# A change to a kernel

A Trainium2 kernel in raw Bass. Each change is traced through the code before it is run; then its result is given, and at the end why.

## The inputs

From the reference program:

~~~python
D_MODEL = 1024
BATCH = 1
SEQ = 1024
DEPTH = 2
DEC_BATCH = 1
DEC_SEQ = 32
PAST_LEN = 512
CHUNK = 64
Q_BLOCK = 128
D_HEAD = 64
H_A = (D_MODEL // 2) // D_HEAD
B_WIDTH = D_MODEL // 2
G_B = 4
B_CHUNK = 128
H_C = (D_MODEL // 2) // D_HEAD
KV_C = max(1, H_C // 4)
H_IDX = 4
D_IDX = 64
TOPK_MAX = 256
D_D = D_MODEL // 2
CONV_W = 3
D_FF = 4 * D_MODEL
N_EVEN = (DEPTH + 1) // 2
N_ODD = DEPTH // 2
EPS = 1e-6
NEG = -1e30
EVEN_SPLITS = (H_A * D_HEAD, H_A * D_HEAD, H_A * D_HEAD, B_WIDTH, B_WIDTH)
ODD_SPLITS = (H_C * D_HEAD, KV_C * D_HEAD, KV_C * D_HEAD, H_IDX * D_IDX, D_IDX, H_IDX, D_D, D_D, D_D)
EVEN_IN = sum(EVEN_SPLITS)
ODD_IN = sum(ODD_SPLITS)
MIX_OUT = H_A * D_HEAD + B_WIDTH
kernel_name = 'hybrid_streaming_encoder_step'
_drawn_inputs = setup_inputs
def setup_inputs(seed: int = 0) -> dict:
    key = jax.random.key(seed)
    ks = iter(jax.random.split(key, 32))
    def nrm(shape, scale=1.0):
        return jax.random.normal(next(ks), shape, jnp.float32) * scale
    def gain(shape):
        return 1.0 + 0.05 * nrm(shape)
    return {
        'x_prompt': nrm((BATCH, SEQ, D_MODEL)),
        'x_sample': nrm((DEC_BATCH, DEC_SEQ, D_MODEL)),
        'cache_a_k': nrm((N_EVEN, DEC_BATCH, PAST_LEN, H_A, D_HEAD)),
        'cache_a_v': nrm((N_EVEN, DEC_BATCH, PAST_LEN, H_A, D_HEAD)),
        'cache_c_k': nrm((N_ODD, DEC_BATCH, PAST_LEN, KV_C, D_HEAD)),
        'cache_c_v': nrm((N_ODD, DEC_BATCH, PAST_LEN, KV_C, D_HEAD)),
        'cache_c_kidx': nrm((N_ODD, DEC_BATCH, PAST_LEN, D_IDX)),
        'state_d_conv': nrm((N_ODD, DEC_BATCH, CONV_W - 1, D_D)),
        'norm_mix_g': gain((DEPTH, D_MODEL)),
        'norm_ffn_g': gain((DEPTH, D_MODEL)),
        'w_in_even': nrm((N_EVEN, D_MODEL, EVEN_IN), D_MODEL ** -0.5),
        'gq_a': gain((N_EVEN, D_HEAD)),
        'gk_a': gain((N_EVEN, D_HEAD)),
        'g_b': gain((N_EVEN, B_WIDTH)),
        'ws_b': nrm((N_EVEN, G_B, B_CHUNK, B_CHUNK), B_CHUNK ** -0.5),
        'bs_b': gain((N_EVEN, G_B, B_CHUNK)),
        'w_out_even': nrm((N_EVEN, MIX_OUT, D_MODEL), MIX_OUT ** -0.5),
        'w_in_odd': nrm((N_ODD, D_MODEL, ODD_IN), D_MODEL ** -0.5),
        'gq_c': gain((N_ODD, D_HEAD)),
        'gk_c': gain((N_ODD, D_HEAD)),
        'conv_w_d': nrm((N_ODD, CONV_W, D_D), CONV_W ** -0.5),
        'w_out_odd': nrm((N_ODD, MIX_OUT, D_MODEL), MIX_OUT ** -0.5),
        'w_ffn1': nrm((DEPTH, D_MODEL, D_FF), D_MODEL ** -0.5),
        'w_ffn2': nrm((DEPTH, D_FF, D_MODEL), D_FF ** -0.5),
    }
def setup_inputs(seed=0):
    import zlib
    import numpy as np
    out = dict(_drawn_inputs(seed))
    spreads = {}
    factors = {'gq_a': 4.208, 'gq_c': 8.0}
    for name, (base, spread) in spreads.items():
        noise = np.random.default_rng([zlib.crc32(name.encode()), seed]).standard_normal(out[name].shape)
        drawn = base * np.exp(spread * noise) if base else spread * noise
        out[name] = __import__('jax').numpy.asarray(drawn.astype(out[name].dtype))
    for name, factor in factors.items():
        out[name] = (out[name] * factor).astype(out[name].dtype)
    return out
~~~

## The kernel

This version passes the check below. Parts that the changes do not touch are left out, as marked.

~~~python
from contextlib import ExitStack
import concourse.bass as bass
from concourse import mybir
F32 = mybir.dt.float32
F32R = mybir.dt.float32r
BF16 = mybir.dt.bfloat16
I32 = mybir.dt.int32
ALU = mybir.AluOpType
ACT = mybir.ActivationFunctionType
P = 128
D = 1024
KT = D // P
TP, TS = 1024, 32
NT = TP + TS
NTT = 9
NCH, CH = 3, NT // 3
FF = 4096
PAST = 512
PT = PAST // P
HD = 64
NH = 8
# ... lines 22 to 27 stand in the diff
EQ, EK, EV, EU, EVB = 0, 4, 8, 12, 16
OQ, OK, OV, OKI, OB, OC, OH = 0, 4, 5, 8, 9, 13, 17
NZ = 21
ODD_UNITS = [(768, 256), (1024, 68), (0, 256), (256, 256), (512, 256),
             (1092, 256), (1348, 256), (1604, 256), (1860, 256), (2116, 256), (2372, 256)]
U_EIN, U_EOUT, U_F0, U_OIN, U_OOUT, U_F1 = 0, 10, 14, 46, 57, 61
J_N0 = 0
J_EIN = 1
E_UNITS = [0, 2, 4, 7, 9, 11, 13, 16, 22, 25]
E_COLS = [2048, 2304, 1536, 1792, 0, 256, 512, 768, 1024, 1280]
E_SVB, E_SQ, E_RQ, E_SK, E_RK = 6, 15, 18, 24, 27
J_EOUT = J_EIN + 31
J_F0 = J_EOUT + 8
J_N2 = J_F0 + 160
J_OI = J_N2 + 1
J_OIN = J_OI + 3
J_OS = J_OIN + 16
J_OR = J_OIN + 20
J_OOUT = J_OR + 5
J_F1 = J_OOUT + 8
NCHUNK = FF // 256
TOPK = 256
TOPK_S = (PAST + TS) // 4
SCORE0 = [0, 0, 0] + [sum(P * (b + 1) for b in range(2, n)) for n in range(3, 9)]
SC_S = sum(P * (b + 1) for b in range(2, 8))
def tok(i):
    return i * P, (P if i < 8 else TS)
def build_encoder(nc, dram):
    ctx = ExitStack()
    with ctx:
# ... lines 58 to 60 left out
        def sem(name):
            return ctx.enter_context(nc.semaphore(name))
        ZB = NT * 4
# ... lines 64 to 68 left out
        Z = at("Z", o_z, [P, NZ, NT])
        xT = at("xT", o_z, [P, KT, NT])
        hid = at("hid", o_h + 4 * ZB, [P, 2, 2, 2, NT], F32R)
        hnf = at("hnf", o_z + KT * ZB, [P, 4, NT])
        rbuf = at("rbuf", o_h + 12 * ZB, [P, 2, NT])
        hz = at("hz", o_z + KT * ZB, [P, 6, 2, NT], F32R)
        sqt = at("sqt", o_z + 20 * ZB, [P, NT])
        h = at("h", o_h, [P, KT, 2, NT], F32R)
        sq = at("sq", o_h, [P, KT, NT])
# ... lines 78 to 80 left out
        rstd = at("rstd", o_e, [P, NT])
# ... lines 82 to 86 left out
        wi = at("wi", o_f + 1824, [P, NTT, 4])
        bs_ = at("bs_", o_f + 1984, [P, 8, 8])
# ... lines 89 to 94 left out
        r_k = at("r_k", o_e + 5760, [P, NT])
# ... lines 96 to 101 left out
        pair = [at(f"pair{i}", o, [P, 2, QC]) for i, o in enumerate((o_e + 13952, o_z + 20 * ZB, o_e + 5760))]
        zs = [abuf2[:, 0, :], abuf2[:, 1, :], abuf2[:, 2, :], abuf[:, 8, :], pair[0][:, 0, :], pair[0][:, 1, :]]
        sp = [pair[1][:, 0, :], pair[1][:, 1, :], pair[2][:, 0, :], pair[2][:, 1, :]]
        tri_r, ctri_r, ident_r, dneg_r = (at(n, o_e + 11904 + 512 * i, [P, P], F32R)
                                          for i, n in enumerate(("tri_r", "ctri_r", "ident_r", "dneg_r")))
        qpa = at("qpa", o_z + EV * ZB, [P, 2, 2, NT])
# ... lines 108 to 117 left out
        score = at("score", o_e, [P, SC_S + PAST + TS])
        PS = ctx.enter_context(nc.psum_tensor("PS", [P, 8, 512], F32))
        def psz(j):
            s = 3 * (j % 2)
            return PS[:, s:s + 3, 0:CH]
        def tri3(a):
            return a.rearrange("p (c n) -> p c n", c=NCH)
        spill = nc.dram_tensor("x_spill", [P, KT * NT], F32).ap()
# ... lines 126 to 128 left out
        job_done = sem("job_done")
        set_free = [sem("set_free0"), sem("set_free1")]
# ... lines 131 to 157 left out
        class Chain:
            def __init__(self, eng, s):
                self.eng, self.s, self.n, self.loop = eng, s, 0, 0
            def link(self, ins):
                self.mark(ins)
                self.sync()
            def mark(self, ins):
                self.n += 1
                ins.then_inc(self.s, 1)
            def sync(self):
                self.eng.wait_ge(self.s, self.n + self.loop)
            def begin(self, i, per):
                self.loop, self.first, self.per = i * per, self.n, per
            def end(self, times):
                assert self.n == self.first + self.per
                self.n, self.loop = self.first + self.per * times, 0
        def evacuated(eng, j, dj2=0):
            eng.wait_ge(set_free[j % 2], j // 2 + 1 + dj2)
        def out_start(eng, dst, src, **kw):
            eng.dma_start(dst, src, **kw).then_inc(out_dma, 16)
# ... lines 178 to 186 left out
        def gemm_tile(pe, j, slot, nk, wcol, wstep, m, rhs, dj2=0, blk=None):
            if j >= 2:
                pe.wait_ge(set_free[j % 2], j // 2 + dj2)
            out = psz(j)
            for k in range(nk):
                if blk is not None:
                    tile_ready(pe, blk, k)
                for n, (a, b) in enumerate(((0, 0), (0, 1), (1, 0))):
# ... lines 195 to 198 left out
            mm.then_inc(job_done, 1)
        def ffn_h(k, b):
            return hz[:, k, b, :] if k < 6 else h[:, k - 6, b, :]
        def gemm_in_unit(pe, u, j, widths=(P, P), du=0, dj2=0, blk=None, rhs=lambda k, b: h[:, k, b, :]):
            pe.wait_ge(w_split, u + 1 + du)
            for t, m in enumerate(widths):
                gemm_tile(pe, j + t, u % 2, KT, t * P, 256, m, rhs, dj2,
                          blk if t == 0 else None)
        def pe_ffn(pe, u0, j0, blkh, c0, times):
# ... lines 208 to 214 left out
            pe.matmul(PS[:, 6, 0:TS], ones[:, :], rstd[:, TP:NT], start=True, stop=True).then_inc(ss_done, 1)
# ... lines 216 to 225 left out
            with pe.Fori(0, 7) as i:
# ... lines 227 to 230 left out
        def act_ffn(act, ch, j0, c0, times):
            for i, (b, c, n) in enumerate(((6, 0, 512), (7, 512, 512), (6, TP, TS))):
                act.wait_ge(ss_done, 3 * (times - 1) + i + 1)
                act.activation(rstd[:, c:c + n], PS[:, b, 0:n], ACT.Sqrt, bias=eps[:, 0:1],
                               scale=1.0 / D).then_inc(rt_done, 1)
            def up(c, dj2=0, dt=0):
                j = j0 if c == 0 else j0 + 2 + 10 * (c - 1)
                for t in range(2):
# ... lines 239 to 243 left out
                    act.activation(hid[:, c % 2, t, 0, :], x, ACT.Copy).then_inc(hhi_done, 1)
            up(0)
            with act.Fori(0, 7) as i:
# ... lines 247 to 249 left out
        def dve_ffn(dve, ch, j0, c0, times):
            dve.wait_ge(rt_done, 3 * times)
            ch.link(dve.reciprocal(rstd[:, :], rstd[:, :]))
            def up(c, dj2=0, dj=0, dt=0):
                j = j0 if c == 0 else j0 + 2 + 10 * (c - 1)
                for t in range(2):
                    n = c0 + 2 * c + t
                    dve.wait_ge(job_done, j + t + 1 + dj)
                    dve.scalar_tensor_tensor(tri3(rbuf[:, t, :]), psz(j + t), 0.0, tri3(rstd[:, :]), ALU.max,
                                             ALU.mult).then_inc(set_free[(j + t) % 2], 1)
                    dve.wait_ge(hhi_done, n + 1 + dt)
                    dve.tensor_tensor(hid[:, c % 2, t, 1, :], rbuf[:, t, :], hid[:, c % 2, t, 0, :].bitcast(F32),
                                      ALU.subtract).then_inc(hid_ready, 1)
            def down(c, dj2=0, dj=0):
                j = j0 + 2 + 10 * c + (2 if c < 15 else 0)
                for m in range(KT):
                    dve.wait_ge(job_done, j + m + 1 + dj)
                    dve.tensor_tensor(tri3(xT[:, m, :]), psz(j + m), tri3(xT[:, m, :]),
                                      ALU.add).then_inc(set_free[(j + m) % 2], 1)
            up(0)
            with dve.Fori(0, 7) as i:
# ... lines 271 to 284 left out
        def act_pre_ffn(act, n):
            for k in range(KT):
# ... lines 287 to 293 left out
                if k == 6:
                    act.wait_ge(job_done, {1: J_F0, 3: J_F1}[n])
                g = GAIN[n] + k
                act.activation(ffn_h(k, 0), xT[:, k, :], ACT.Copy, scale=gv[:, g:g + 1]).then_inc(hi_done, 1)
        def dve_pre_ffn(dve, n, j0):
            dve.wait_ge(x_back, 16 * (n // 2 + 1))
            for k in range(KT):
                dve.wait_ge(job_done, j0 + k + 1)
                dve.tensor_tensor(tri3(xT[:, k, :]), psz(j0 + k), tri3(xT[:, k, :]),
                                  ALU.add).then_inc(set_free[(j0 + k) % 2], 1)
                g = GAIN[n] + k
                dve.wait_ge(hi_done, 8 * NBLK[n] + k + 1)
                dve.scalar_tensor_tensor(ffn_h(k, 1), xT[:, k, :], gv[:, g:g + 1], ffn_h(k, 0).bitcast(F32),
                                         ALU.mult, ALU.subtract).then_inc(h_ready, 1)
                dve.wait_ge(sq_done, 8 * (n - 1) + k + 1)
                if k >= 1:
                    if k >= 2:
                        dve.wait_ge(ss_add, 7 * (n // 2) + k - 1)
                    dve.tensor_tensor(rstd[:, :], rstd[:, :], sqt[:, :], ALU.add).then_inc(ss_add, 1)
# ... lines 313 to 315 left out
        def act_x_sums(act):
            act.wait_ge(xss_set, 1)
            for i in range(NTT):
                m = tok(i)[1]
                act.wait_ge(x_in[i], 16)
                act.activation(xsq[0:m, i, :], xtok[0:m, i, :], ACT.Square,
                               accum_out=xss[0:m, 0, i:i + 1]).then_inc(xss_done, 1)
            act.wait_ge(xss_done, NTT)
            act.activation(xss[:, 1, :], xss[:, 0, :], ACT.Sqrt, bias=eps[:, 0:1], scale=1.0 / D).then_inc(xss_done, 1)
        def dve_x_diag(dve, ch):
            dve.wait_ge(xss_done, NTT + 1)
            ch.link(dve.reciprocal(xss[:, 0, :], xss[:, 1, :]))
            for i in range(NTT):
                dve.tensor_scalar(diag[:, i, :], ident[:, :], xss[:, 0, i:i + 1], None, ALU.mult).then_inc(xd_done, 1)
        def pe_x_spread(pe):
            pe.wait_ge(xd_done, NTT)
            d = diag[:, :, :].rearrange("p i n -> p (i n)")
            for c in range(NCH):
                mm = pe.matmul(psz(J_N0)[:, c, :], ones[:, :], d[:, c * CH:(c + 1) * CH], start=True, stop=True)
            mm.then_inc(job_done, 1)
        def act_norm(act, n):
            j = NJOB[n]
            if n == 0:
                act.wait_ge(xT_ready, NTT)
                act.dma_start(spill, xT[:, :, :].rearrange("p k n -> p (k n)")).then_inc(spilled, 16)
                act.wait_ge(job_done, j + 1)
                act.activation(tri3(rstd[:, :]), psz(j), ACT.Copy).then_inc(set_free[j % 2], 1)
            else:
# ... lines 344 to 347 left out
                act.wait_ge(job_done, j + 1)
                act.activation(tri3(rstd[:, :]), psz(j), ACT.Sqrt, bias=eps[:, 0:1],
                               scale=1.0 / D).then_inc(set_free[j % 2], 1)
            for k in range(KT):
                act.wait_ge(hf_done, 4 * n + k + 1)
                act.activation(h[:, k, 0, :], hnf[:, k % 4, :], ACT.Copy).then_inc(hi_done, 1)
        def pe_norm(pe, n):
            j = NJOB[n]
            pe.wait_ge(set_free[j % 2], j // 2)
            for k in range(KT):
                pe.wait_ge(sq_done, 8 * (n - 1) + k + 1)
                for c in range(NCH):
                    mm = pe.matmul(psz(j)[:, c, :], ones[:, :], sq[:, k, c * CH:(c + 1) * CH],
                                   start=(k == 0), stop=(k == KT - 1))
            mm.then_inc(job_done, 1)
        def dve_norm(dve, ch, n):
            evacuated(dve, NJOB[n])
            if n > 0:
                ch.link(dve.reciprocal(rstd[:, :], rstd[:, :]))
            g0 = GAIN[n]
            for k in range(KT + 1):
                if k < KT:
                    if k >= 4:
                        tile_ready(dve, NBLK[n], k - 4)
                    dve.scalar_tensor_tensor(hnf[:, k % 4, :], xT[:, k, :], gv[:, g0 + k:g0 + k + 1], rstd[:, :],
                                             ALU.mult, ALU.mult).then_inc(hf_done, 1)
                if k % 2:
                    dve.wait_ge(hi_done, 8 * NBLK[n] + k)
                    dve.tensor_tensor(h[:, k - 1, 1, :], hnf[:, (k - 1) % 4, :], h[:, k - 1, 0, :].bitcast(F32),
                                      ALU.subtract).then_inc(h_ready, 1)
        def pool_norm(pool, n):
            for k in range(1, KT, 2):
                pool.wait_ge(hi_done, 8 * NBLK[n] + k + 1)
                pool.tensor_tensor(h[:, k, 1, :], hnf[:, k % 4, :], h[:, k, 0, :].bitcast(F32),
                                   ALU.subtract).then_inc(h_odd, 1)
        def act_mix(act, b, slots, done, count, stored, bytes_):
            act.wait_ge(done, count)
# ... lines 385 to 387 left out
            for k, s in enumerate(slots):
                act.activation(h[:, k, 0, :], Z[:, s, :], ACT.Copy).then_inc(hi_done, 1)
            act.wait_ge(h_ready, HB[b] + 8)
            act.dma_start(xT[:, :, :].rearrange("p k n -> p (k n)"), spill).then_inc(x_back, 16)
        def dve_mix(dve, b, slots):
            for k, s in enumerate(slots):
                dve.wait_ge(hi_done, 8 * b + k + 1)
                dve.tensor_tensor(h[:, k, 1, :], Z[:, s, :], h[:, k, 0, :].bitcast(F32),
                                  ALU.subtract).then_inc(h_ready, 1)
# ... lines 397 to 404 left out
        def act_squares(act, s0, sq0, cnt):
            for t in range(cnt):
                act.activation(Z[:, sq0 + t, :], Z[:, s0 + t, :], ACT.Square).then_inc(zsq, 1)
        def act_root(act, r, j, cnt):
            act.wait_ge(job_done, j + 1)
            act.activation(tri3(r[0:32 * cnt, :]), psz(j)[0:32 * cnt], ACT.Sqrt,
                           bias=eps[0:32 * cnt, 0:1]).then_inc(set_free[j % 2], 1)
        def pe_sums(pe, tiles, j, q0, used=0):
            pe.wait_ge(set_free[j % 2], j // 2)
            for t, x in enumerate(tiles):
                pe.wait_ge(zsq, q0 + t + 1)
                for c in range(NCH):
                    mm = pe.matmul(psz(j)[32 * t:32 * t + 32, c, :], heads[:, :], x[:, c * CH:(c + 1) * CH],
# ... lines 418 to 420 left out
            mm.then_inc(job_done, 1)
        def dve_spread4(dve, ch, x):
            ch.link(dve.memset(x[:, :, :], 0.0))
# ... lines 424 to 429 left out
        def pe_spread4(pe, x, r, j, group):
            pe.wait_ge(sp4, group)
            pe.wait_ge(zr, group + 1)
            for t in range(4):
                pe.wait_ge(set_free[(j + t) % 2], (j + t) // 2)
                for c in range(NCH):
                    mm = pe.matmul(psz(j + t)[:, c, :], x[:, t, :], r[:, c * CH:(c + 1) * CH], start=True, stop=True)
                mm.then_inc(job_done, 1)
        def pe_spread(pe, r, j, cnt, group):
            pe.wait_ge(zr, group + 1)
            for t in range(cnt):
                pe.wait_ge(set_free[(j + t) % 2], (j + t) // 2)
# ... lines 442 to 444 left out
                mm.then_inc(job_done, 1)
# ... lines 446 to 448 left out
        def dve_scale(dve, s0, g, j, cnt):
            for t in range(cnt):
                dve.wait_ge(job_done, j + t + 1)
                dve.scalar_tensor_tensor(tri3(Z[:, s0 + t, :]), tri3(Z[:, s0 + t, :]), gv[:, g:g + 1], psz(j + t),
                                         ALU.mult, ALU.mult).then_inc(set_free[(j + t) % 2], 1)
# ... lines 454 to 475 left out
        def act_v_turns(act):
            for i in range(NTT):
                _, m = tok(i)
                act.wait_ge(v_turned, i + 1)
                act.activation(vtok[0:m, i, :], PS[0:m, 6 + i % 2, :], ACT.Copy).then_inc(v_read, 1)
# ... lines 481 to 488 left out
        def read_k_turns(eng, par):
            for n in range(par, NTT, 2):
                _, m = tok(n)
# ... lines 492 to 521 left out
        def dve_spatial(dve, ch):
            for i in range(NTT):
                _, m = tok(i)
# ... lines 525 to 534 left out
            for i in range(NTT):
# ... lines 536 to 540 left out
                dve.tensor_tensor(x, PS[:, 6 + i % 2, :].rearrange("p (g q) -> p g q", g=4)[:, :, 0:m],
                                  wsb[:, :, 0:m], ALU.add).then_inc(sg_rd, 1)
                dve.wait_ge(sg_rd, 2 * i + 1)
                u = Z[:, EU:EU + 4, c0:c0 + m]
                dve.tensor_tensor(u, x, u, ALU.mult).then_inc(sg_rd, 1)
        def pe_even_proj(pe):
# ... lines 547 to 557 left out
            pe.wait_ge(set_free[j % 2], j // 2)
            for t in range(4):
                pe.wait_ge(zsq, t + 1)
                for c in range(NCH):
                    mm = pe.matmul(psz(j)[:, c, :], ones[:, :], Z[:, EK + t, c * CH:(c + 1) * CH],
                                   start=(t == 0), stop=(t == 3))
            mm.then_inc(job_done, 1)
# ... lines 565 to 574 left out
        def act_even_proj(act):
            def tiles(n, s, func=ACT.Copy):
                for t in range(2):
                    j = J_EIN + E_UNITS[n] + t
                    act.wait_ge(job_done, j + 1)
                    act.activation(tri3(Z[:, s + t, :]), psz(j), func).then_inc(set_free[j % 2], 1)
# ... lines 581 to 587 left out
            act.wait_ge(job_done, j + 1)
            act.activation(tri3(r_q), psz(j), ACT.Sqrt, bias=eps[:, 0:1], scale=1.0 / 512).then_inc(set_free[j % 2], 1)
# ... lines 590 to 606 left out
        def dve_even_proj(dve, ch):
            evacuated(dve, J_EIN + E_SVB)
            ch.link(dve.reciprocal(r_q, r_q))
            for t in range(4):
                dve.scalar_tensor_tensor(Z[:, EVB + t, :], Z[:, EVB + t, :], gv[:, G_VB + t:G_VB + t + 1],
                                         r_q, ALU.mult, ALU.mult).then_inc(zn, 1)
# ... lines 613 to 648 left out
        def pe_stick(pe):
# ... lines 650 to 652 left out
            for it in range(NS + 4):
# ... lines 654 to 680 left out
                if 0 <= s < NS:
# ... lines 682 to 691 left out
                    h0 = (2 * p + e) * HD
                    pe.matmul(PS[64 * e:64 * e + 64, 6 + g % 2, c0:QC], vtok[:, kt, h0:h0 + HD],
                              zs[s % 6][:, c0:QC], start=first(s), stop=last(s),
                              skip_group_check=True).then_inc(a_pv, 1)
        def dve_stick(dve, ch):
            for x, y in ((tri_r, tri), (ctri_r, ctri), (ident_r, ident), (dneg_r, dneg)):
                dve.tensor_copy(x[:, :], y[:, :]).then_inc(a_c, 1)
            for it in range(NS + 4):
# ... lines 700 to 717 left out
                if 0 <= s < NS:
# ... lines 719 to 721 left out
                    dve.scalar_tensor_tensor(z, PS[:, 4 + STEPS[s][3], c0:QC], -1.0, z,
                                             ALU.mult, ALU.add).then_inc(a_t, 1)
# ... lines 724 to 729 left out
        def act_stick(act, ch):
            for it in range(NS + 4):
                if it < NS:
# ... lines 733 to 735 left out
                    ch.link(act.activation(x, x, ACT.Exp))
                    act.activation(x, x, ACT.Ln, bias=1.0).then_inc(a_l, 1)
# ... lines 738 to 744 left out
                if 0 <= s < NS:
# ... lines 746 to 749 left out
                    act.activation(spr[:, s % 4, 0, c0:QC], sp[s % 4][:, c0:QC], ACT.Copy).then_inc(a_hi, 1)
        def pool_stick(pool):
            def queries(p):
                for e in range(2):
                    pool.tensor_scalar(qpa[:, p % 2, e, 0:TP], Z[:, EQ + p, 0:TP], heads[:, e:e + 1],
                                       HD * HD ** -0.5, ALU.mult, ALU.mult).then_inc(a_q, 1)
# ... lines 756 to 761 left out
            for s in range(NS):
# ... lines 763 to 767 left out
                pool.tensor_tensor(spr[:, s % 4, 1, c0:QC], sp[s % 4][:, c0:QC],
                                   spr[:, s % 4, 0, c0:QC].bitcast(F32), ALU.subtract).then_inc(a_lo, 1)
# ... lines 770 to 786 left out
        def pe_sample_stick(pe):
# ... lines 788 to 794 left out
            for kt in range(5):
# ... lines 796 to 798 left out
                for hh in range(NH):
                    e, p = hh % 2, hh // 2
                    r = slice(64 * e, 64 * e + 64)
                    key = kpT[r, p, kt * P:(kt + 1) * P] if kt < 4 else Z[r, EK + p, TP:NT]
                    mm = pe.matmul(PS[0:n, bank + e, p * TS:(p + 1) * TS], key, Z[r, EQ + p, TP:NT],
# ... lines 804 to 814 left out
            for hh in range(NH):
                e, p = hh % 2, hh // 2
                for kt in range(5):
                    m = P if kt < 4 else TS
                    v = vpt[:, kt, hh * HD:(hh + 1) * HD] if kt < 4 else vtok[0:TS, 8, hh * HD:(hh + 1) * HD]
# ... lines 820 to 822 left out
        def dve_sample_stick(dve, ch):
# ... lines 824 to 826 left out
            for kt in range(5):
# ... lines 828 to 830 left out
                ch.link(dve.tensor_scalar(sz[0:n, kt, :].rearrange("p (e c) -> p e c", e=2),
                                          PS[0:n, b0:b0 + 2, 0:P], HD ** -0.5, None, ALU.mult))
                if kt == 4:
                    x = sz[0:TS, kt, :].rearrange("p (h q) -> p h q", h=NH)
                    ch.link(dve.tensor_tensor(x, x, dneg[0:TS, 0:TS].unsqueeze(1).to_broadcast([TS, NH, TS]), ALU.add))
                dve.scalar_tensor_tensor(sl[0:n, kt, :], sz[0:n, kt, :], -1.0, sz[0:n, kt, :], ALU.mult,
                                         ALU.min).then_inc(b_na, 1)
            dve.wait_ge(out_k, 32)
            for kt in range(5):
                n = P if kt < 4 else TS
                dve.wait_ge(b_l, kt + 1)
                dve.scalar_tensor_tensor(ssp[0:n, kt, :], sz[0:n, kt, :], 0.0, sl[0:n, kt, :],
                                         ALU.max, ALU.add).then_inc(b_sp, 1)
            for kt in range(5):
                n = P if kt < 4 else TS
                dve.wait_ge(b_s, kt + 1)
                dve.scalar_tensor_tensor(sw[0:n, kt, :], PS[0:n, kt, 0:SW], -1.0, sz[0:n, kt, :],
                                         ALU.mult, ALU.add).then_inc(b_t, 1)
            dve.wait_ge(b_pv, 1)
            dve.tensor_copy(Z[:, EQ:EQ + 4, TP:NT],
                            PS[:, 7, 0:P].rearrange("p (t q) -> p t q", t=4)).then_inc(att_a, 1)
        def act_sample_stick(act, ch):
            for kt in range(5):
# ... lines 854 to 856 left out
                ch.link(act.activation(x, x, ACT.Exp))
                act.activation(x, x, ACT.Ln, bias=1.0).then_inc(b_l, 1)
# ... lines 859 to 873 left out
        cinp = r2("cinp", 45056, [P, 4, NT + 4])
        st = r2("st", 62016, [P, 4, 72])
        yc = r2("yc", 63168, [P, NT + 2])
        ytap = at("ytap", o_z + OC * ZB, [P, NT + 2])
        zslot = lambda name, s, shape: at(name, o_z + s * ZB, shape)
        rl = [zslot("rl0", 9, [P, D]), zslot("rl1", 10, [P, D])]
        qiP = zslot("qiP", 16, [P, 4, NT])
        kiD = zslot("kiD", 11, [P, NT])
        kipT = zslot("kipT", 12, [P, PAST])
        kitok = zslot("kitok", 13, [P, NTT, HD])
        kipt = zslot("kipt", 14, [P, PT, P])
        kic = zslot("kic", 15, [P, NTT, 68])
        reach = at("reach", o_z + 6 * ZB, [P, SC_S + PAST + TS], BF16)
        qp = at("qp", o_z + 6 * ZB, [P, 2, NH, P])
        kS = Z[:, 8, :]
        kip_in, kid_in = sem("kip_in"), sem("kid_in")
        i_tp, i_rd = sem("i_tp"), sem("i_rd")
        i_mm, i_relu, i_acc = sem("i_mm"), sem("i_relu"), sem("i_acc")
        ki_out, out_c = sem("ki_out"), sem("out_c")
        sel_done = sem("sel_done")
# ... lines 894 to 900 stand in the diff
        qp_ready = sem("qp_ready")
        c_l, c_m, c_e, c_t, c_pt, c_pv = (sem(x) for x in ("c_logits", "c_max", "c_exp", "c_turned", "c_pt", "c_pv"))
        c_q, c_qt, c_at = sem("c_q"), sem("c_qt"), sem("c_at")
# ... lines 904 to 910 stand in the diff
            Zf = Z[:, :, :].rearrange("p s n -> p (s n)")
            with act.Fori(0, n // 2) as i:
                for t in range(2):
                    act.wait_ge(job_done, j0 + t + 1 + i * 2)
                    dst = Zf[:, bass.ds(i * (2 * NT) + (s0 + t) * NT, NT)]
                    act.activation(tri3(dst), psz(j0 + t), func).then_inc(set_free[(j0 + t) % 2], 1)
        def pe_odd(pe):
            gemm_in_unit(pe, U_OIN, J_OI, blk=3)
            gemm_in_unit(pe, U_OIN + 1, J_OI + 2, widths=(68,))
            pe.wait_ge(kip_in, 32)
            evacuated(pe, J_OI + 1)
            evacuated(pe, J_OI + 2)
            for i in range(PT):
                mm = pe.transpose(PS[:, 2, i * P:(i + 1) * P], kipt[:, i, :], ident[:, :])
            mm.then_inc(i_tp, 1)
            for i in range(NTT):
                c0, m = tok(i)
                mm = pe.transpose(PS[0:m, i // 7, (i % 7) * 68:(i % 7 + 1) * 68], Z[0:68, OKI, c0:c0 + m],
                                  ident[0:68, 0:68])
            mm.then_inc(i_tp, 1)
            pe.wait_ge(i_rd, 7)
            pe.wait_ge(kid_in, 16)
            for n in range(28):
                bi, hh = n // 4, n % 4
# ... lines 935 to 937 left out
                if bi < 6:
                    b = bi + 2
                    q = qiP[:, hh, b * P:(b + 1) * P]
                    for c in range(0, SCN[bi], 512):
                        w = min(512, SCN[bi] - c)
                        mm = pe.matmul(PS[:, b0 + c // 512, 0:w], q, kiD[:, c:c + w], start=True, stop=True)
                else:
                    q = qiP[:, hh, TP:NT]
                    pe.matmul(PS[0:TS, b0, :], q, kipT[:, :], start=True, stop=True)
                    mm = pe.matmul(PS[0:TS, b0 + 1, 0:TS], q, kiD[:, TP:NT], start=True, stop=True)
                mm.then_inc(i_mm, 1)
            pe.wait_ge(i_relu, 28)
            with pe.Fori(0, 4) as i:
                for s in range(2):
                    gemm_in_unit(pe, U_OIN + 2 + s, J_OIN + 2 * s, du=i * 2, dj2=i * 2)
            pe_sums(pe, [Z[:, x, :] for x in O_SQ[:4]], J_OS, 12, used=2)
            pe_sums(pe, [Z[:, O_SQ[4], :]], J_OS + 1, 16)
            gemm_in_unit(pe, U_OIN + 10, J_OIN + 18)
# ... lines 956 to 982 left out
            for it in range(72 + 3):
                t = it
                if t < 72:
# ... lines 986 to 998 left out
                    else:
                        q = qp[:, b % 2, hh, 0:TS]
                        pe.matmul(PS[0:TS, b0, :], q, kpTc[:, 0 if g == e else 1, :], start=True, stop=True)
                        mm = pe.matmul(PS[0:TS, b0 + 1, 0:TS], q, keys[:, TP:NT], start=True, stop=True)
# ... lines 1003 to 1020 left out
                if 0 <= t < 72:
# ... lines 1022 to 1026 left out
                    o = PS[0:(P if b < 8 else TS), 6, hh * HD:(hh + 1) * HD]
                    n = b + 1 if b < 8 else 5
                    for kt in range(n):
                        if b < 8:
                            w, v = pT[:, t % 2, kt * P:(kt + 1) * P], vtc[:, kt, g * HD:(g + 1) * HD]
                        elif kt < 4:
                            w, v = pT[:, t % 2, kt * TS:(kt + 1) * TS], vptc[:, kt, g * HD:(g + 1) * HD]
                        else:
                            w, v = pT[0:TS, t % 2, kt * TS:(kt + 1) * TS], vtc[0:TS, 8, g * HD:(g + 1) * HD]
# ... lines 1036 to 1040 left out
            pe.wait_ge(c_at, 9)
            pe_outproj(pe, U_OOUT, J_OOUT, 4)
        def act_odd(act, ch):
            for t in range(2):
                act.wait_ge(job_done, J_OI + t + 1)
                act.activation(tri3(qiP[:, 2 * t, :]), psz(J_OI + t), ACT.Copy, scale=heads[:, 0:1])
                act.activation(tri3(qiP[:, 2 * t + 1, :]), psz(J_OI + t), ACT.Copy,
                               scale=heads[:, 1:2]).then_inc(set_free[(J_OI + t) % 2], 1)
            act.wait_ge(job_done, J_OI + 3)
            act.activation(tri3(kiD[0:64, :]), psz(J_OI + 2)[0:64], ACT.Copy)
            act.activation(tri3(Z[0:68, OKI, :]), psz(J_OI + 2)[0:68], ACT.Copy)\
               .then_inc(set_free[(J_OI + 2) % 2], 1)
            for n in range(28):
                bi = n // 4
                act.wait_ge(i_mm, n + 1)
                if n >= 2:
                    act.wait_ge(i_acc, n - 1)
                m = ROWS[bi]
                act.activation(rl[n % 2][0:m, 0:SCN[bi]], banks(2 * (n % 4), SCN[bi], m), ACT.Relu,
# ... lines 1060 to 1081 stand in the diff
                if t >= 3:
                    act.wait_ge(sq_used, t - 2)
                act.activation(Z[:, O_SQ[t], :], Z[:, OQ + t, :], ACT.Square).then_inc(zsq, 1)
            act_root(act, Z[:, 6, :], J_OS, 4)
            act_root(act, Z[:, 7, :], J_OS + 1, 1)
            act_z_evac(act, J_OIN + 18, OB + 10, 2, ACT.Copy)
            for t in range(72):
                b, hh = t // 8, t % 8
                m, n = (P, (b + 1) * P) if b < 8 else (TS, PAST + TS)
                act.wait_ge(c_m, t + 1)
                act.activation(Lb[0:m, t % 3, 0:n], Lb[0:m, t % 3, 0:n], ACT.Exp, bias=st[0:m, 1, t:t + 1],
                               accum_out=st[0:m, 2, t:t + 1]).then_inc(c_e, 1)
                if t >= 2:
                    act_pt(act, t - 2)
            act_pt(act, 70)
            act_pt(act, 71)
            act_mix(act, 4, [0, 1, 2, 3, 9, 10, 11, 12], c_at, 9, out_c, 128)
        def act_pt(act, t):
            b = t // 8
            act.wait_ge(c_t, t + 1)
            if t >= 2:
                act.wait_ge(c_pv, t - 1)
            if b < 8:
                n = (b + 1) * P
                act.activation(pT[:, t % 2, 0:n], banks(4, n, P), ACT.Copy).then_inc(c_pt, 1)
            else:
                act.activation(pT[0:TS, t % 2, P:P + TS], PS[0:TS, 4, P:P + TS], ACT.Copy).then_inc(act_step, 1)
                act.activation(pT[:, t % 2, 0:P], PS[:, 4, 0:P], ACT.Copy).then_inc(c_pt, 1)
        def dve_odd(dve, ch):
            dve.wait_ge(i_tp, 1)
            dve.tensor_copy(kipT[:, :], PS[:, 2, :]).then_inc(i_rd, 1)
            dve.wait_ge(i_tp, 2)
            for i0, n, m, b in ((0, 7, P, 0), (7, 1, P, 1), (8, 1, TS, 1)):
# ... lines 1115 to 1121 stand in the diff
                m = ROWS[bi]
                tile = bi + 2 if bi < 6 else 8
                s = score[0:m, SC0[bi]:SC0[bi] + SCN[bi]]
                x, w = rl[n % 2][0:m, 0:SCN[bi]], wi[0:m, tile, hh:hh + 1]
                dve.wait_ge(i_relu, n + 1)
                if hh == 0:
                    dve.tensor_scalar(s, x, w, None, ALU.mult).then_inc(i_acc, 1)
                else:
                    dve.wait_ge(i_acc, n)
                    dve.scalar_tensor_tensor(s, x, w, s, ALU.mult, ALU.add).then_inc(i_acc, 1)
# ... lines 1132 to 1185 stand in the diff
                s = score[0:m, SC0[bi]:SC0[bi] + n]
                gt, eq, rank = (sel[0:m, r, 0:n] for r in range(3))
                thr = bs_[0:m, THR, bi:bi + 1]
                ch.link(dve.tensor_scalar(gt, s, thr, 0.0, ALU.is_gt, ALU.add, accum_out=bs_[0:m, GT, bi:bi + 1]))
                ch.link(dve.tensor_tensor(bs_[0:m, GT, bi:bi + 1], bs_[0:m, KV, bi:bi + 1],
                                          bs_[0:m, GT, bi:bi + 1], ALU.subtract))
                ch.link(dve.tensor_scalar(eq, s, thr, None, ALU.is_equal))
                ch.link(dve.tensor_tensor_scan(rank, eq, eq, 0.0, ALU.add, ALU.max))
                ch.link(dve.scalar_tensor_tensor(eq, rank, bs_[0:m, GT, bi:bi + 1], eq, ALU.is_le, ALU.mult))
                ch.link(dve.tensor_tensor(gt, gt, eq, ALU.add))
                ins = dve.tensor_scalar(s, gt, -1.0, BIG, ALU.add, ALU.mult)
                if bi < 6:
                    ch.link(ins)
            ins.then_inc(sel_free, 1)
            dve_recip(dve, Z[:, 6, :], J_OS, 4)
            dve_recip(dve, Z[:, 7, :], J_OS + 1, 1)
            dve_spread4(dve, ch, spread4o)
            dve.wait_ge(job_done, J_OR)
            ch.link(dve.memset(m01[:, :, :], 0.0))
            ch.link(dve.memset(m01[0:64, 0, 64:128], NEG))
            dve.memset(m01[0:64, 1, 192:256], NEG).then_inc(sel_done, 1)
            dve.wait_ge(sel_done, 1)
            dve_scale(dve, OQ, G_QC, J_OR, 4)
# ... lines 1209 to 1221 left out
            for t in range(72):
# ... lines 1223 to 1226 left out
                else:
                    mask = score[0:m, SC0[b - 2]:SC0[b - 2] + n]
# ... lines 1229 to 1231 left out
                ch.link(dve.tensor_tensor_reduce(Lb[0:m, t % 3, 0:n], banks(2 * (t % 2), n, m), mask, HD ** -0.5,
                                                 -3e38, ALU.add, ALU.max, st[0:m, 0, t:t + 1]))
                dve.tensor_scalar(st[0:m, 1, t:t + 1], st[0:m, 0, t:t + 1], -1.0, None, ALU.mult).then_inc(c_m, 1)
# ... lines 1235 to 1242 left out
        def dve_block_norm(dve, ch, b):
# ... lines 1244 to 1247 left out
            ch.link(dve.reciprocal(r, st[0:m, 2, 8 * b:8 * b + 8]))
            if b >= 1:
                dve.wait_ge(c_qt, b)
            dve.tensor_tensor(attq[0:m, :].rearrange("p (h d) -> p h d", h=8),
                              PS[0:m, 6, :].rearrange("p (h d) -> p h d", h=8),
                              r.unsqueeze(2).to_broadcast([m, 8, HD]), ALU.mult).then_inc(c_q, 1)
        def dve_block_out(dve, b):
# ... lines 1255 to 1257 left out
            dve.tensor_copy(Z[:, OQ:OQ + 4, c0:c0 + m],
                            PS[:, 7, 0:4 * m].rearrange("p (k q) -> p k q", k=4)).then_inc(c_at, 1)
        def pool_odd(pool):
            step = [0]
            def link(ins):
                step[0] += 1
                ins.then_inc(y_done, 1)
                pool.wait_ge(y_done, step[0])
            def queries(b):
# ... lines 1267 to 1269 left out
                for e in range(2):
                    pool.tensor_scalar(qp[:, b % 2, e:NH:2, 0:m], Z[:, OQ:OQ + 4, c0:c0 + m], heads[:, e:e + 1],
                                       float(HD), ALU.mult, ALU.mult).then_inc(qp_ready, 1)
# ... lines 1273 to 1279 left out
            for z0, z1, c in ((0, TP, 2), (TP, NT, TP + 4)):
                pool.tensor_tensor(cinp[:, :, c:c + z1 - z0], Z[:, OC:OC + 4, z0:z1], Z[:, OH:OH + 4, z0:z1],
                                   ALU.mult).then_inc(cv_done, 1)
            queries(2)
            pool.wait_ge(cv_done, 3)
            for k in range(4):
                x = [cinp[:, k, j:j + NT + 2] for j in range(3)]
                w = [gv[:, G_CW + 4 * j + k:G_CW + 4 * j + k + 1] for j in range(3)]
                link(pool.tensor_scalar(yc[:, :], x[0], w[0], None, ALU.mult))
                for j in (1, 2):
                    link(pool.tensor_scalar(ytap[:, :], x[j], w[j], None, ALU.mult))
                    link(pool.tensor_tensor(yc[:, :], yc[:, :], ytap[:, :], ALU.add))
                for z0, z1, y0 in ((0, TP, 0), (TP, NT, TP + 2)):
                    z = Z[:, OB + k, z0:z1]
                    link(pool.tensor_tensor(z, z, yc[:, y0:y0 + z1 - z0], ALU.mult))
# ... lines 1295 to 1297 left out
        def sp_odd(sp_, weights):
# ... lines 1299 to 1305 left out
            sp_.wait_ge(job_done, J_N2 + 1)
# ... lines 1307 to 1312 left out
            sp_.wait_ge(i_rd, 7)
# ... lines 1314 to 1320 left out
            sp_.wait_ge(job_done, J_OR)
# ... lines 1322 to 1342 left out
            for name, c in (("prompt", TP), ("sample", NT + 2)):
# ... lines 1344 to 1359 left out
        def _(sp_):
            xp = dram["x_prompt"][0].rearrange("(i p) d -> i p d", p=P)
            for i in range(NTT):
                src = xp[i] if i < 8 else dram["x_sample"][0]
                sp_.dma_start(xtok[0:tok(i)[1], i, :], src).then_inc(x_in[i], 16)
# ... lines 1365 to 1371 left out
            for dst, src in loads:
                sp_.dma_start(dst, src, allow_slow_non_contiguous=True).then_inc(vecs, 16)
            def weights(u, src, width=256, du=0):
# ... lines 1375 to 1377 left out
                dst = stage_in[s][:, :, 0:width] if src.shape[1] == KT else stage_dn[s]
                sp_.dma_start(dst, src).then_inc(w_stage[s], 16)
# ... lines 1380 to 1382 left out
            def ffn_units(u0, w1, w2):
                weights(u0, w1[:, :, 0:256])
                with sp_.Fori(0, NCHUNK - 1) as c:
                    weights(u0 + 1, w1[:, :, bass.ds(c * 256 + 256, 256)], du=c * 2)
                    weights(u0 + 2, w2[:, bass.ds(c * 2, 2), :], du=c * 2)
                weights(u0 + 31, w2[:, 30:32, :])
            for n, c in enumerate(E_COLS):
# ... lines 1390 to 1396 left out
            sp_.wait_ge(job_done, J_EIN + 27)
# ... lines 1398 to 1424 left out
        def _(pool):
# ... lines 1426 to 1432 left out
            pool.affine_select(out=tri[:, :], in_=ones[:, :], compare_op=ALU.is_ge, fill=0.0, base=0,
                               pattern=[[-1, P]], channel_multiplier=1).then_inc(consts, 1)
            pool.affine_select(out=ctri[:, :], in_=ones[:, :], compare_op=ALU.is_gt, fill=0.0, base=0,
                               pattern=[[1, P]], channel_multiplier=-1).then_inc(consts, 1)
            pool.affine_select(out=dneg[:, :], in_=dneg[:, :], compare_op=ALU.is_ge, fill=0.0, base=0,
# ... lines 1438 to 1454 left out
            def split(u, du=0, ds=0, dj=0):
                s = u % 2
                pool.wait_ge(w_stage[s], 16 * (u // 2 + 1) + ds)
                if u >= 2:
                    pool.wait_ge(job_done, last_job(u - 2) + 1 + dj)
                pool.tensor_tensor(w_sp[:, s, 0, :], stage[:, s, :], ones[:, 0:1].to_broadcast([P, UN]),
                                   ALU.mult).then_inc(w_hi_done, 1)
                pool.wait_ge(w_hi_done, u + 1 + du)
                pool.tensor_tensor(w_sp[:, s, 1, :], stage[:, s, :], w_sp[:, s, 0, :].bitcast(F32),
                                   ALU.subtract).then_inc(w_split, 1)
            def split_ffn(u0):
                for n in range(3):
                    split(u0 + n)
                with pool.Fori(0, NCHUNK - 2) as i:
                    for n in (3, 4):
                        split(u0 + n, du=i * 2, ds=i * 16, dj=i * 10)
# ... lines 1471 to 1489 left out
        def _(act):
# ... lines 1491 to 1509 left out
            for i in range(1, NTT, 2):
                act.wait_ge(y_tp, i + 1)
                act.activation(xtok[0:tok(i)[1], i, :].rearrange("p (b n) -> p b n", b=2),
                               PS[0:tok(i)[1], 2 * (i % 4):2 * (i % 4) + 2, :], ACT.Copy).then_inc(y_rd[1], 1)
        @block.vector
        def _(dve):
            ch = Chain(dve, dve_step)
            dve.memset(xss[:, :, :], 1.0).then_inc(xss_set, 1)
            ch.link(dve.memset(heads[:, :], 0.0))
            ch.link(dve.memset(spread[:, :], 0.0))
            ch.link(dve.memset(heads[0:64, 0:1], 1.0 / HD))
            ch.link(dve.memset(heads[64:128, 1:2], 1.0 / HD))
            for r in range(0, P, 32):
                ch.link(dve.memset(spread[r:r + 2, 64:128], 1.0))
                ch.link(dve.memset(spread[r:r + 1, 64:128], 0.0))
                ch.link(dve.memset(spread[r:r + 1, 0:64], 1.0))
# ... lines 1526 to 1550 left out
        def _(pe):
# ... lines 1552 to 1596 left out
def kernel(**inputs):
# ... lines 1598 to 1603 left out
    for name in _INS:
        a = _np.ascontiguousarray(inputs[name])
        arrays[f"in_{name}"] = a
        dram[name] = nc.dram_tensor(f"in_{name}", a.shape, _mybir.dt.from_np(a.dtype), kind="ExternalInput").ap()
    for name, shape in _OUTS:
        dram[name] = nc.dram_tensor(f"out_{name}", shape, _mybir.dt.float32, kind="ExternalOutput").ap()
# ... lines 1610 to 1612 left out
~~~

## The check

Each version is built for the chip and then run in the instruction-level simulator with its race detector on. The run must end, and the outputs must be finite and agree with the reference within bounds. A version can fail by a data race, a semaphore race, a deadlock, NaN or inf, wrong values, a read of memory that it has not written, or a refusal by the build. The simulator fills memory that was never written with NaN and refuses most reads of bytes that still belong to an earlier tile.

## Change 1, to the kernel above

~~~diff
--- before.py
+++ after.py
@@ -22,6 +22,7 @@
 EPS = 1e-6
 SPMAX = 20.0
 NEG = -1e30
+SC_UP = 2.0 ** 24
 BIG = 1e30
 QC = 512
 UN = 2048
@@ -894,7 +895,7 @@
         sel_free = sem("sel_free")
         spread4o = zslot("spread4o", 8, [P, 4, P])
         O_SQ = [8, 19, 20, 8, 19]
-        ge_done, ge_sum = sem("ge_done"), sem("ge_sum")
+        cand_set, act_count = sem("cand_set"), sem("act_count")
         c_tp, c_rd = sem("c_tp"), [sem("c_rd_dve"), sem("c_rd_act")]
         ks_in, cp_in, cst_in = sem("ks_in"), sem("cp_in"), sem("cst_in")
         cv_done, y_done = sem("cv_done"), sem("y_done")
@@ -904,7 +905,7 @@
         ROWS = [P] * 6 + [TS]
         SC0 = [SCORE0[b] for b in range(2, 8)] + [SC_S]
         SCN = [P * (b + 1) for b in range(2, 8)] + [PAST + TS]
-        ACT_BLOCKS, DVE_BLOCKS = (5, 4, 3, 2), (6, 1, 0)
+        ACT_BLOCKS, DVE_BLOCKS = (5, 4, 3), (2, 1, 6, 0)
         def banks(b, n, m):
             return PS[0:m, b:b + 2, :].rearrange("p b n -> p (b n)")[:, 0:n]
         def act_z_evac(act, j0, s0, n, func):
@@ -1060,22 +1061,22 @@
                                scale=HD * HD ** -0.5).then_inc(i_relu, 1)
             act.wait_ge(i_acc, 28)
             act.wait_ge(ki_out, 32)
-            def count(n, dn=0):
-                for x, bi in enumerate(ACT_BLOCKS):
-                    act.wait_ge(ge_done, 4 * n + x + 1 + dn)
-                    m = reach[:, SC0[bi]:SC0[bi] + SCN[bi]]
-                    act.activation(m, m, ACT.Copy, accum_out=bs_[:, 2, bi:bi + 1]).then_inc(ge_sum, 1)
-            Zf = Z[:, :, :].rearrange("p s n -> p (s n)")
+            def count(n):
+                act.wait_ge(cand_set, n + 1)
+                for bi in ACT_BLOCKS:
+                    r = slice(SC0[bi], SC0[bi] + SCN[bi])
+                    act.activation(reach[:, r], score[:, r], ACT.Sign, scale=-1.0, bias=bs_[:, n % 2, bi:bi + 1],
+                                   accum_out=bs_[:, 2, bi:bi + 1]).then_inc(act_count, 1)
             count(0)
             count(1)
-            for a, b, s0 in ((0, 3, OQ), (3, 6, OB - 6)):
-                with act.Fori(a, b) as i:
-                    for t, steps in enumerate(((2, 3), (4, 5, 6))):
-                        for n in steps:
-                            count(n, i * 20)
-                        act.wait_ge(job_done, J_OIN + t + 1 + i * 2)
-                        dst = Zf[:, bass.ds(i * (2 * NT) + (s0 + t) * NT, NT)]
-                        act.activation(tri3(dst), psz(J_OIN + t), ACT.Copy).then_inc(set_free[(J_OIN + t) % 2], 1)
+            n = 2
+            for t in range(12):
+                for _ in range(2 + t % 2):
+                    count(n)
+                    n += 1
+                act.wait_ge(job_done, J_OIN + t + 1)
+                act.activation(tri3(Z[:, (OQ if t < 6 else OB - 6) + t, :]), psz(J_OIN + t),
+                               ACT.Copy).then_inc(set_free[(J_OIN + t) % 2], 1)
             act_z_evac(act, J_OIN + 12, OB + 6, 4, ACT.Copy)
             act.wait_ge(sel_free, 1)
             for t in range(5):
@@ -1115,7 +1116,7 @@
                 c = (i0 - 7 * b) * 68
                 src = PS[0:m, b, c:c + n * 68].rearrange("p (i d) -> p i d", d=68)
                 dve.tensor_copy(kitok[0:m, i0:i0 + n, :], src[:, :, 0:HD]).then_inc(i_rd, 1)
-                dve.tensor_scalar(wi[0:m, i0:i0 + n, :], src[:, :, HD:68], 4 ** -0.5, None, ALU.mult).then_inc(i_rd, 1)
+                dve.tensor_scalar(wi[0:m, i0:i0 + n, :], src[:, :, HD:68], SC_UP * 4 ** -0.5, None, ALU.mult).then_inc(i_rd, 1)
             dve.wait_ge(i_rd, 7)
             for n in range(28):
                 bi, hh = n // 4, n % 4
@@ -1132,54 +1133,59 @@
                 if hh == 3 and bi < 6:
                     dve.wait_ge(i_acc, n + 1)
                     ch.link(dve.memset(score[0:64, SC0[bi] + SCN[bi] - 64:SC0[bi] + SCN[bi]], NEG))
-            THR, CAND, CNT, FLIP, BIT, KV, KEPT, NEXT = range(8)
+            CNT, KV, KEPT, THR, UP, LOW = range(2, 8)
             f = lambda r, a=0, b=7: bs_[:, r, a:b]
             u = lambda r, a=0, b=7: bs_[:, r, a:b].bitcast(I32)
             dve.wait_ge(i_acc, 28)
             ch.mark(dve.memset(f(CNT), 0.0))
-            ch.mark(dve.memset(u(KEPT), 0))
             ch.mark(dve.memset(u(THR), -1))
-            ch.mark(dve.memset(u(CAND), 0))
-            ch.mark(dve.memset(f(FLIP), -2.0))
-            ch.mark(dve.memset(bs_[:, KV, 0:6], float(TOPK)))
-            ch.mark(dve.memset(bs_[:, KV, 6:7], float(TOPK_S)))
+            for bi in range(7):
+                n, k = SCN[bi], TOPK if bi < 6 else TOPK_S
+                ch.mark(dve.memset(bs_[:, KV, bi:bi + 1], float(n - 2 * k + 1 if bi in ACT_BLOCKS else n - k)))
+            dve.memset(u(0), 0).then_inc(cand_set, 1)
             ch.sync()
-            def count(bi, **kw):
-                r = slice(SC0[bi], SC0[bi] + SCN[bi])
-                m = ROWS[bi]
-                if bi in ACT_BLOCKS:
-                    return dve.tensor_scalar(reach[:, r], score[:, r], bs_[:, CAND, bi:bi + 1], None, ALU.is_ge)
-                return dve.tensor_scalar(reach[0:m, r], score[0:m, r], bs_[0:m, CAND, bi:bi + 1], 0.0,
-                                         ALU.is_ge, ALU.add, accum_out=bs_[0:m, CNT, bi:bi + 1])
-            def bit(n, dn=0):
-                for bi in ACT_BLOCKS:
-                    count(bi).then_inc(ge_done, 1)
-                ch.mark(dve.tensor_tensor(u(THR), u(THR), u(KEPT), ALU.bitwise_xor))
-                ch.mark(dve.tensor_scalar(f(FLIP), f(FLIP), 0.5, None, ALU.mult))
-                if n == 0:
-                    ch.mark(dve.memset(u(BIT), 1 << 30))
-                else:
-                    ch.mark(dve.tensor_scalar(u(BIT), u(BIT), 1, None, ALU.logical_shift_right))
-                for bi in DVE_BLOCKS[:-1]:
-                    ch.mark(count(bi))
+            for n in range(32):
+                now, nxt = n % 2, (n + 1) % 2
+                dve.wait_ge(cand_set, n + 1)
+                for bi in DVE_BLOCKS:
+                    r, m = slice(SC0[bi], SC0[bi] + SCN[bi]), ROWS[bi]
+                    ch.mark(dve.tensor_scalar(reach[0:m, r], score[0:m, r], bs_[0:m, now, bi:bi + 1], 0.0,
+                                              ALU.is_lt, ALU.add, accum_out=bs_[0:m, CNT, bi:bi + 1]))
+                if n < 31:
+                    bit = 1 << (30 - n)
+                    ch.mark(dve.tensor_scalar(u(UP), u(now), bit, None, ALU.bitwise_xor))
+                    ch.mark(dve.tensor_scalar(u(nxt), u(THR), bit, None, ALU.bitwise_xor))
                 ch.sync()
-                ch.mark(dve.tensor_tensor(u(NEXT), u(THR), u(BIT), ALU.bitwise_xor))
-                ch.mark(count(DVE_BLOCKS[-1]))
-                ch.sync()
-                dve.wait_ge(ge_sum, 4 * n + 4 + dn)
-                ch.link(dve.tensor_tensor(f(KEPT), f(CNT), f(KV), ALU.is_ge))
-                ch.link(dve.tensor_tensor(u(KEPT), f(KEPT), f(FLIP), ALU.mult))
-                ch.link(dve.tensor_tensor(u(CAND), u(NEXT), u(KEPT), ALU.bitwise_xor))
-                if n == 0:
-                    ch.link(dve.memset(f(FLIP), float(1 << 31)))
-            bit(0)
-            bit(1)
-            with dve.Fori(0, 10) as i:
-                ch.begin(i, 30)
-                for n in range(3):
-                    bit(2 + n, i * 12)
-            ch.end(10)
-            THR = CAND
+                dve.wait_ge(act_count, 3 * n + 3)
+                ch.link(dve.tensor_tensor(u(KEPT), f(CNT), f(KV), ALU.is_le))
+                if n < 31:
+                    dve.copy_predicated(u(nxt), u(KEPT), u(UP)).then_inc(cand_set, 1)
+                ch.link(dve.copy_predicated(u(THR), u(KEPT), u(now)))
+            LO16, HI16, SIGN, CARRY, STEP = LOW, UP, CNT, 1, KEPT
+            ch.link(dve.tensor_scalar(u(KEPT), u(THR), 0x7F800000, None, ALU.bitwise_and))
+            ch.link(dve.scalar_tensor_tensor(f(THR), f(KEPT), 0.0, f(THR), ALU.is_gt, ALU.mult))
+            ch.mark(dve.tensor_scalar(u(LO16), u(THR), 65535, None, ALU.bitwise_and))
+            ch.mark(dve.tensor_scalar(u(HI16), u(THR), 16, None, ALU.logical_shift_right))
+            ch.sync()
+            ch.link(dve.tensor_scalar(f(STEP), u(HI16), 32768.0, -2.0, ALU.is_ge, ALU.mult))
+            ch.link(dve.scalar_tensor_tensor(u(LO16), f(STEP), 1.0, u(LO16), ALU.add, ALU.add))
+            ch.mark(dve.tensor_scalar(f(CARRY), u(LO16), 65536.0, None, ALU.is_ge))
+            ch.mark(dve.tensor_scalar(f(SIGN), u(LO16), 0.0, None, ALU.is_lt))
+            ch.sync()
+            ch.link(dve.tensor_tensor(f(CARRY), f(CARRY), f(SIGN), ALU.subtract))
+            ch.mark(dve.tensor_tensor(u(HI16), f(CARRY), u(HI16), ALU.add))
+            ch.mark(dve.scalar_tensor_tensor(u(LO16), f(CARRY), -65536.0, u(LO16), ALU.mult, ALU.add))
+            ch.sync()
+            ch.link(dve.tensor_scalar(u(HI16), u(HI16), 16, None, ALU.logical_shift_left))
+            ch.link(dve.tensor_tensor(u(UP), u(HI16), u(LO16), ALU.bitwise_or))
+            for bi in range(7):
+                r, m = slice(SC0[bi], SC0[bi] + SCN[bi]), ROWS[bi]
+                ch.mark(dve.memset(bs_[:, KV, bi:bi + 1], float(TOPK if bi < 6 else TOPK_S)))
+                ch.mark(dve.tensor_scalar(reach[0:m, r], score[0:m, r], bs_[0:m, UP, bi:bi + 1], 0.0,
+                                          ALU.is_ge, ALU.add, accum_out=bs_[0:m, CNT, bi:bi + 1]))
+            ch.sync()
+            ch.link(dve.tensor_tensor(u(KEPT), f(CNT), f(KV), ALU.is_ge))
+            ch.link(dve.copy_predicated(u(THR), u(KEPT), u(UP)))
             GT = CNT
             for bi in range(7):
                 m, n = ROWS[bi], SCN[bi]
~~~

### Trace

1. Hunks in order.
- `SC_UP = 2.0 ** 24` is added.
- Semaphores `ge_done, ge_sum` become `cand_set, act_count`.
- `ACT_BLOCKS` becomes (5,4,3) and `DVE_BLOCKS` becomes (2,1,6,0).
- ScalarE's `count` reads `score` and bias row `n % 2` of `bs_`, and writes `reach` and row 2. Its two Fori loops become twelve straight evacuations.
- `wi` is scaled by 2^24.
- VectorE's search becomes 32 unrolled bits over rows 0 and 1 (candidates), 2 CNT, 3 KV, 4 KEPT, 5 THR, 6 UP and 7 LOW. A one-ulp step up and an exact recount follow.

2. Trip counts. ScalarE runs `count(0)` and `count(1)`, then 2 counts for even t and 3 for odd t over 12 tiles: 30, so 32 in all. Each adds 3 to `act_count`, total 96. VectorE waits for 3n+3, which is 3 at n=0, 48 at n=15 and 96 at n=31. `cand_set` gets 1 from `dve.memset(u(0), 0)` and 31 from the `copy_predicated` on `u(nxt)`, total 32. The last wait is n+1=32. The totals match, and each value has one producer engine.

3. Can the loop deadlock with the matmuls? ScalarE waits for `J_OIN + t + 1`. TensorE waits only for `set_free` at j//2 and for weights. VectorE's search waits on no job. Tile 0 follows counts 0 to 3, tile 11 follows count 31, and `sel_free` comes after all of them on VectorE. There is no cycle.

4. Evacuation targets. Old: slots 2i+t for i=0..2, then 2i+t+OB-6 for i=3..5. New: `(OQ if t < 6 else OB - 6) + t`, giving 0..5 and 9..14. These are the same slots. The old `act.wait_ge(i_acc, 28)` and `act.wait_ge(ki_out, 32)` still stand ahead, so `rl`, `kiD`, `kipT` and `kitok` are dead as before. The `set_free` parity (J_OIN + t) % 2 and its one increment per tile are the same.

5. Does ScalarE read a candidate row while VectorE rewrites it? At bit n VectorE writes row nxt by `tensor_scalar(u(nxt), u(THR), bit, ...)` before waiting for 3n+3. Row nxt was the candidate row of bit n-1. Its three readers finished under the 3(n-1)+3 = 3n wait, and VectorE's own readers are under `ch.sync()`. At n=0 row 1 has no reader. The parity keeps the rows apart.

6. CNT. ScalarE writes columns 5, 4 and 3 of row 2 after `cand_set` n+1. For n+1 > 1, that increment follows the linked `tensor_tensor(u(KEPT), f(CNT), f(KV), ...)`, so CNT has been read. At n=0 the CNT memset is marked but not synced before the memset that raises `cand_set`. The PSUM page of the Trainium skill calls VectorE's queue strict FIFO and says attached increments fire on completion, so the later memset's increment stands behind the earlier one. VectorE's columns 2, 1, 6 and 0 are disjoint from ScalarE's.

7. `score` and `reach`. VectorE waits for `i_acc` 28 before raising `cand_set`, and the NEG memsets are linked. Blocks 3 to 5 all have 128 rows. `reach` slices are disjoint by block. The final recount over all seven comes after `act_count` 96. `reach` covers 9536 B from slot 6, reaching 1088 B into slot 8. Slot 8's new users come after `sel_free` or on VectorE after the search. This closes.

8. Arithmetic of the sign count. The sum is L-G, tested against n-2k+1. With G = n-L-E this reads 2L+E <= 2n-2k+1. E of 0 or 1 gives L <= n-k exactly. E of 2 or more can reject the true threshold. Relu sums tie at exactly 0, so that case is real. The left side grows with the candidate, so the search then stops one representable value lower. The printed step up and exact `is_ge` recount against TOPK repair that.

9. Search by bits. THR starts at 0xFFFFFFFF. If candidate 0 passes, THR=0 and the next is 0x40000000. If it fails, the next is 0xBFFFFFFF. Bit 30-n then refines, and at n=30 the bit is 1. The last candidate is tested at n=31 with now=1, and `copy_predicated(u(THR), ..., u(now))` stores it. Scaled scores keep their order. -1e30 is below every needed threshold: block 2 has 320 open keys against 256.

10. Step up. For THR=0x4B000000: HI16=0x4B00, STEP 0, LO16=0+1, so UP=0x4B000001. For 0xCB000000: STEP -2, LO16=-1, SIGN=1, CARRY=-1, HI16=0xCAFF, LO16=65535, so UP=0xCAFFFFFF, which is higher by one. For 0xCB00FFFF: LO16 becomes 65534. All values stay below 2^24, so fp32 is exact, and the logical ops work on raw bits.

11. Zero tie in the lower half. The search ends at 0x80000001. The exponent mask makes KEPT 0 and THR ±0. With -0, HI16=32768, LO16=-1 and UP=0x7FFFFFFF, a NaN. `is_ge` with it is false, the count is 0, and THR stays at -0. The later `is_gt` and `is_equal` treat that as zero, so the selection is right.

12. Unused lanes. Column 6 has 32 counted rows. Lanes 32 to 127 keep CNT=0 <= 408 and are always kept, so THR climbs to 0x7FFFFFFF. `scalar_tensor_tensor(f(THR), f(KEPT), 0.0, f(THR), ...)` reads and writes these as fp32 NaN. Does this reach an output? Column 6's threshold is used as `bs_[0:m, THR, bi:bi + 1]` with m=32, and the recount uses `0:m` too. The NaN stays in dead lanes. It is the clearest exposure if intermediates are examined.

13. Written before read, and row aliases. Rows 6 and 7, and row 1 as CARRY, are each written before their reads, with link or sync between. CNT reused as SIGN spans columns 0..6 and is overwritten by the recount. KV columns are all rewritten. GT=CNT afterwards has its own `accum_out`. Both `copy_predicated` operands start on partition 0 in SBUF, and the immediates are exact in fp32.

14. Weighing. Counts, parity and buffers close, and the tie repair holds. The riskiest new access is the fp32 use of THR in dead lanes, confined by `bs_[0:m, THR, ...]`. Next comes ScalarE's bias read, closed by `dve.wait_ge(act_count, 3 * n + 3)`. The forecast is a pass, with residual doubt on intermediate NaN.

Verdict before the run: it passes the check (chance of passing: 60 in 100).

### Result

The version produced NaN or inf.

~~~text
NonfiniteError: bs__68 has 96 nonfinite elements, 10.714285714285714%
~~~

## Trying a fix

Step 12 found it: the 96 elements are lanes 32 to 127 of column 6, out of 128 x 7 in `f(KEPT)` or `f(THR)`. Dead lanes need finite thresholds before fp32 use; step 11's live -0 also needs its NaN `UP` prevented.

~~~diff
--- before.py
+++ after.py
@@ -1163,6 +1163,10 @@
                 ch.link(dve.copy_predicated(u(THR), u(KEPT), u(now)))
             LO16, HI16, SIGN, CARRY, STEP = LOW, UP, CNT, 1, KEPT
+            for r in range(TS, P, 32):
+                ch.mark(dve.memset(bs_[r:r + 32, THR, 6:7], 0.0))
+            ch.sync()
             ch.link(dve.tensor_scalar(u(KEPT), u(THR), 0x7F800000, None, ALU.bitwise_and))
             ch.link(dve.scalar_tensor_tensor(f(THR), f(KEPT), 0.0, f(THR), ALU.is_gt, ALU.mult))
+            ch.link(dve.tensor_scalar(f(THR), f(THR), 0.0, None, ALU.add))
             ch.mark(dve.tensor_scalar(u(LO16), u(THR), 65535, None, ALU.bitwise_and))
             ch.mark(dve.tensor_scalar(u(HI16), u(THR), 16, None, ALU.logical_shift_right))
~~~

The memsets follow the last linked write of THR and are synced before its exponent is masked, so dead lanes enter as 0. Adding 0.0 turns -0 into +0, whose step is 0x00000001 instead of NaN; the exact recount still rejects it at a zero tie. The four added increments run through `Chain`, outside any loop. The remaining risks are the untried integer step and subnormal comparison, or a later value fault hidden so far. Chance of passing: 82 in 100.

The patched version passed the check.

The run confirms that zeroing the 96 lanes before the float use cures the fault for the check; the patched version was not run on a chip. The added 0.0 for -0 was not tested alone. Step 11's selection is right even with the NaN in `UP`, but the recount reads it as a float in `bs_[0:m, UP, bi:bi + 1]`, so by the check's rule a live row that ended at -0 would be refused as well. "Outside any loop" holds for `Fori`; three memsets stand in an unrolled Python loop. Nothing of the change is given up.

## Why change 1 failed

The rule is the check's own: outputs aside, a nonfinite value in an operand that VectorE reads as a float fails the run, as the message on `bs_` shows. Before the change the same lanes also held NaN bit patterns, but candidates and THR were updated only through the integer view `u`; `f` covered only CNT, KEPT, FLIP and KV. Thresholds were read as floats only for counted rows, or for `ACT_BLOCKS`, whose 128 rows are all filled.

On a chip. Only the checker objects to this; by the code and the pages no harm to the result on a chip follows (not run).

The trace in hindsight. Step 12 derived the faulty value correctly, then closed with "The NaN stays in dead lanes", and step 14 forecast a pass. The unchecked assumption was that only NaN reaching an output counts. The check lists "NaN or inf" as a failure of its own, without limiting it to outputs, and `f(THR)` is a float access over all 128 partitions. In the same lanes the mask leaves 0x7F800000 in KEPT, which `f(KEPT)` reads as +inf; step 12 did not name it. That full-range access beside the `0:m` counts showed the failure before the run.

Step 11 described a second NaN, in UP after a threshold of -0. The patched version prevents it with `dve.tensor_scalar(f(THR), f(THR), 0.0, None, ALU.add)`, which turns -0 into +0. Whether the inputs ever reach that case is not shown by the runs.

Step 13's "is overwritten by the recount" holds only for rows `0:m`. In column 6 lanes 32 to 127 keep the finite SIGN value, which the last `f(CNT)` reads without harm.

To carry over. When an integer bit search runs over rows whose counts are never filled, work out the bit pattern those rows end with, and check every later float-typed read that covers them, since the check fails on NaN or inf in unused lanes too.
